# A change to a kernel

A Trainium2 kernel in Tile for eight cores. Each change is traced through the code before it is run; then its result is given, and at the end why.

## The inputs

From the reference program:

~~~python
D_MODEL = 1024
BATCH = 1
SEQ = 1024
DEPTH = 1
CHUNK = 64
D_SHORT = D_MODEL
D_CONF = D_MODEL
SHORT_K = 3
CONF_K = 31
D_FF = -(-8 * D_MODEL // (3 * 256)) * 256
N_MOD = 6
EPS = 1e-6
LN_EPS = 1e-5
SPLITS = (D_SHORT, 2 * D_SHORT, 3 * D_SHORT,
          3 * D_SHORT + D_CONF, 3 * D_SHORT + 2 * D_CONF,
          3 * D_SHORT + 2 * D_CONF + D_MODEL)
D_IN = 3 * D_SHORT + 2 * D_CONF + 2 * D_MODEL
kernel_name = 'hybrid_shortconv_conformer_gated_block'
_drawn_inputs = setup_float32
def setup_float32(seed: int = 0) -> dict:
    key = jax.random.key(0)
    ks = jax.random.split(key, 20)
    n = jax.random.normal
    d = D_MODEL
    return {
        'x': n(ks[0], (BATCH, SEQ, d), jnp.float32),
        'c': n(ks[1], (BATCH, d), jnp.float32),
        'w_ada': n(ks[2], (DEPTH, d, N_MOD * d), jnp.float32) * (0.5 * d ** -0.5),
        'b_ada': n(ks[3], (DEPTH, N_MOD * d), jnp.float32) * 0.02,
        'norm_mix_g': 1.0 + 0.05 * n(ks[4], (DEPTH, d), jnp.float32),
        'w_in': n(ks[5], (DEPTH, d, D_IN), jnp.float32) * d ** -0.5,
        'conv_short_w': n(ks[6], (DEPTH, SHORT_K, D_SHORT), jnp.float32) * SHORT_K ** -0.5,
        'w_short_out': n(ks[7], (DEPTH, D_SHORT, d), jnp.float32) * D_SHORT ** -0.5,
        'conv_conf_w': n(ks[8], (DEPTH, CONF_K, D_CONF), jnp.float32) * CONF_K ** -0.5,
        'conv_conf_b': n(ks[9], (DEPTH, D_CONF), jnp.float32) * 0.02,
        'conf_ln_g': 1.0 + 0.05 * n(ks[10], (DEPTH, D_CONF), jnp.float32),
        'conf_ln_b': n(ks[11], (DEPTH, D_CONF), jnp.float32) * 0.02,
        'w_conf_out': n(ks[12], (DEPTH, D_CONF, d), jnp.float32) * D_CONF ** -0.5,
        'w_o': n(ks[13], (DEPTH, d, d), jnp.float32) * d ** -0.5,
        'norm_ffn_g': 1.0 + 0.05 * n(ks[14], (DEPTH, d), jnp.float32),
        'w_ffn_in': n(ks[15], (DEPTH, d, 2 * D_FF), jnp.float32) * d ** -0.5,
        'w_ffn_out': n(ks[16], (DEPTH, D_FF, d), jnp.float32) * D_FF ** -0.5,
        'final_norm_g': 1.0 + 0.05 * n(ks[17], (d,), jnp.float32),
    }
def setup_float32(seed=0):
    import zlib
    import numpy as np
    out = dict(_drawn_inputs(seed))
    spreads = {}
    factors = {'norm_mix_g': 3.012,
     'conv_conf_b': 25.169,
     'conf_ln_g': 46.514,
     'conf_ln_b': 64.0,
     'norm_ffn_g': 4.231}
    for name, (base, spread) in spreads.items():
        noise = np.random.default_rng([zlib.crc32(name.encode()), seed]).standard_normal(out[name].shape)
        drawn = base * np.exp(spread * noise) if base else spread * noise
        out[name] = __import__('jax').numpy.asarray(drawn.astype(out[name].dtype))
    for name, factor in factors.items():
        out[name] = (out[name] * factor).astype(out[name].dtype)
    return out
def setup_inputs():
    return {k: jnp.asarray(v).astype(jnp.bfloat16) for k, v in setup_float32(0).items()}
~~~

## The kernel

This version passes the check below. Parts that the changes do not touch are left out, as marked.

~~~python
import numpy as np
import ml_dtypes
from concourse import mybir, bass
from concourse.libnrt import get_dma_mask_from_physical
from concourse.libnrt import logical_to_physical_core_id
AF = mybir.ActivationFunctionType
ALU = mybir.AluOpType
BF = mybir.dt.bfloat16
F32 = mybir.dt.float32
N8 = 8
D = 1024
FF = 2816
HF = FF // 2
NF = HF // 128
EPS = 1e-6
LN_EPS = 1e-5
HALO = 32
W = HALO + 256
UW = W + 4
def input_shard_spec():
    every = ("core_a", "core_b", "hbm")
    return {
        "w_ada": (None, every, None),
        "c": (None, every),
        "conv_conf_b": (None, "hbm"),
        "conv_short_w": (None, None, "hbm"),
        "conv_conf_w": (None, None, "hbm"),
        "w_o": (None, "hbm", None),
        "w_ffn_out": (None, "hbm", None),
    }
def bits(mask):
    return bin(mask).count("1")
def kernel(tc, ins, outs):
    nc = tc.nc
# ... lines 35 to 46 left out
    pair_np = np.tile(np.eye(64, dtype=np.float32), (2, 2))
    pairs = nc.inline_tensor(pair_np, name="pairs")
    ud = nc.dram_tensor("ud", [512, UW], BF)
    gpid = nc.partition_id()
    pid = nc.sync.partition_id()
    par = pid % 2
    q = pid // 2
    ppid = nc.gpsimd.partition_id()
    vpar = nc.vector.partition_id() % 2
    import contextlib
    ENG = mybir.EngineType
    with contextlib.ExitStack() as st:
        sb = st.enter_context(tc.sbuf_pool(name="sb", bufs=1))
        wp = st.enter_context(tc.sbuf_pool(name="wp", bufs=11))
        wk = st.enter_context(tc.sbuf_pool(name="wk", bufs=2))
        ps = st.enter_context(tc.psum_pool(name="ps", bufs=8))
        share = {"U4": "A", "x1": "A", "CW": "B", "hm": "B", "cw": "C", "pp": "C", "cw2": "I", "h2T": "hT",
                 "wa1": "G", "z": "G", "xn": "H", "zs": "H", "vsq": "I", "fin": "I", "c3": "J", "xa": "J",
                 "mx": "u", "sa": "cv", "ob": "xnh", "e4": "xh", "x1r": "xt", "fg": "G"}
        def T(shape, dt, name):
            return sb.tile(shape, dt, name=name, tag=share.get(name, name))
        def mmt(shape, dt, name):
            return ps.tile(shape, dt, name=name, tag="mm")
        ms1 = T([128, 512], BF, "ms1")
        ms2 = T([128, 2, 512], BF, "ms2")
        mr1 = T([36, 1, 512], BF, "mr1")
        mr2 = T([36, 2, 512], BF, "mr2")
        vr = T([128, 4, 256], BF, "vr")
        yr = T([128, 4, 256], BF, "yr")
        rp = [T([128, 1024], BF, f"rp{t}") for t in range(2)]
        re4 = T([128, 2, 512], BF, "re4")
        gather = T([128, 8, 1024], BF, "gather")
        recvs = [mr1[0:32], mr2[0:32], vr, yr, rp[0], rp[1], re4, gather]
        cc = st.enter_context(tc.collective(replica_groups=[list(range(8))], shared_outs=[r[:] for r in recvs], sems=21))
        s_m1, s_m2, s_v, s_y, s_p00, s_p01, s_p10, s_p11, s_e0, s_e1 = cc.sems[:10]
        s_p = [[s_p00, s_p01], [s_p10, s_p11]]
        s_e = [s_e0, s_e1]
        waves = (((1,), (4, 5), (2, 3), (6, 7)), ((1,), (4,), (5,), (3,), (2,), (7,), (6,)))
        s_o = [cc.sems[10:14], cc.sems[14:21]]
        st.enter_context(tc.manual_schedule(engines={ENG.PE, ENG.Pool, ENG.DVE, ENG.Activation}))
        def to_sib(dst, src, sem):
            for arm in tc.SwitchCoreId([ENG.Pool], n=128):
                pa = arm.pa
                cc.remote_dma(dst, src, remote_sem=sem, pid=pa.pnc ^ 1, routing_id=pa.rid,
                              dma_engine_mask=get_dma_mask_from_physical(pa.phys, pa.phys ^ 1))
            cc.wait_inc(sem, 16, acquire=[dst])
        hist = []
        def after(a, b):
            tc.add_manual_dep(a.ins, b.ins.name, mybir.DependencyInfo(mybir.DependencyClass.Sync, mybir.DependencyReason.DATA), reason="order")
        def wload(dst, src, depth=2):
            i = nc.sync.dma_start(out=dst, in_=src)
            if len(hist) >= depth:
                after(i, hist[-depth])
            hist.append(i)
            return i
# ... lines 102 to 105 left out
        wada = ins["w_ada"][0]
        wa1 = T([128, 2048], BF, "wa1")
        nc.sync.dma_start(out=wa1[:], in_=wada[:, 0:2048])
        cT = T([128, 1], BF, "cT")
        nc.scalar.dma_start(out=cT[:], in_=ins["c"].rearrange("o p -> p o"))
        nc.scalar.preload_act_table(AF.Silu)
        xh = T([32, 1024], BF, "xh")
        xt = T([128, 2, 1024], BF, "xt")
        nc.sync.dma_start(out=xt[:, 0], in_=x[bass.ds(q * 256, 128), :])
        nc.sync.dma_start(out=xh[:], in_=x[bass.ds((q * 256 + 992) % 1024, 32), :])
        nc.sync.dma_start(out=xt[:, 1], in_=x[bass.ds(q * 256 + 128, 128), :])
        r128 = lambda ap: ap.rearrange("(r c) -> r c", c=128)
        nc.scalar.dma_start(out=mr1[32:36, 0, :], in_=ins["b_ada"][0, 0:2048].rearrange("(g c) -> g c", c=512))
        ct = T([128, 164], BF, "ct")
        nc.sync.dma_start(out=ct[:], in_=consts[:, :])
        ident = ct[:, :128]
        eye32 = ct[:, 128:160]
        sel = ct[0:36, 160:164]
        vg = T([8, 128], BF, "vg")
        nc.sync.dma_start(out=vg[:], in_=r128(ins["norm_mix_g"][0]))
        cs = T([128, 32], BF, "cs")
        nc.scalar.activation(cs[:], cT[:].to_broadcast([128, 32]), AF.Silu)
        NV = 40
        vecs = T([NV, 128], BF, "vecs")
        w_in = ins["w_in"][0].rearrange("(k p) (j e) -> p k j e", p=128, j=7)
        wseg = {}
        def load_in(j, pieces=2):
            t = wp.tile([128, 8, 512], BF, name=f"win{j}", tag="w")
            n = 8 // pieces
            wseg[j] = t
            return [wload(t[:, i * n:(i + 1) * n, :], w_in[:, i * n:(i + 1) * n, j, bass.ds(par * 512, 512)]) for i in range(pieces)]
        def load_cols(j, i):
            if i == 0:
                wseg[j] = wp.tile([128, 8, 512], BF, name=f"win{j}", tag="w")
            return wload(wseg[j][:, :, 256 * i:256 * i + 256], w_in[:, :, j, bass.ds(par * 512 + 256 * i, 256)])
        load_cols(3, 0)
        w4a = load_cols(4, 0)
        nc.sync.dma_start(out=vecs[0:8, :], in_=r128(ins["norm_ffn_g"][0]))
        nc.sync.dma_start(out=vecs[8:12, :], in_=r128(ins["conv_conf_b"][0]))
        nc.sync.dma_start(out=vecs[12:24, :], in_=ins["conv_short_w"][0].rearrange("k (t c) -> (k t) c", c=128))
        cwsrc = ins["conv_conf_w"][0]
        nc.sync.dma_start(out=cw[0:7, :, :], in_=cwsrc[0:28, :].rearrange("(j s) c -> j s c", s=4))
        nc.sync.dma_start(out=mr2[32:36], in_=ins["b_ada"][0, 2048:6144].rearrange("(h g c) -> g h c", h=2, c=512))
        nc.sync.dma_start(out=cw[7:8, 0:3, :], in_=cwsrc[28:31, :].unsqueeze(0))
        sibo = (1 - ppid % 2) * 512
        owno = (ppid % 2) * 512
        for n_, r0 in (("conf_ln_g", 24), ("conf_ln_b", 32)):
            nc.gpsimd.dma_start(out=vecs[r0:r0 + 4, :], in_=r128(ins[n_][0, bass.ds(owno, 512)]))
            nc.gpsimd.dma_start(out=vecs[r0 + 4:r0 + 8, :], in_=r128(ins[n_][0, bass.ds(sibo, 512)]))
        mask = T([128, 1], F32, "mask")
        nc.gpsimd.dma_start(out=mask[:], in_=masks[bass.ds(ppid, 1), :].rearrange("o p -> p o"))
        mhalf = T([128, 1], F32, "mhalf")
        nc.gpsimd.memset(mhalf[:], -0.5)
        ones = T([128, 128], BF, "ones")
        nc.gpsimd.memset(ones[:], 1.0 / 1024.0)
        u = T([128, 4, UW], BF, "u")
        nc.gpsimd.memset(u[:, :, W:], 0.0)
        load_cols(3, 1)
        load_cols(4, 1)
        load_in(1)
        load_in(2)
        wa2 = wp.tile([128, 4096], BF, name="wa2", tag="w")
        wload(wa2[:, 0:2048], wada[:, 2048:4096])
# ... lines 169 to 174 left out
        def load_half(name):
            t = wp.tile([128, 8, 512], BF, name="w" + name, tag="w")
            src = ins[name][0]
            wload(t[:, 0:4, :], src[bass.ds(ow, 512), bass.ds(ow, 512)].rearrange("(k p) e -> p k e", p=128))
            wload(t[:, 4:8, :], src[bass.ds(so, 512), bass.ds(ow, 512)].rearrange("(k p) e -> p k e", p=128))
            return t
        w_o = wp.tile([128, 4, 1024], BF, name="wo", tag="w")
# ... lines 182 to 192 left out
        for m in range(6):
            n = 256 if m < 5 else 128
            t = wp.tile([128, 8, 512], BF, name=f"wfi{m}", tag="w")
            wload(t[:, :, 0:n], wfi[:, :, bass.ds(par * HF + m * 256, n)])
            wload(t[:, :, 256:256 + n], wfi[:, :, bass.ds(par * HF + (FF + m * 256), n)])
            wf.append(t)
        wfo = []
        for m in range(3):
            n = 4 if m < 2 else 3
            t = wp.tile([128, 4, 1024], BF, name=f"wfo{m}", tag="w")
            for r in range(0, n, 2):
# ... lines 204 to 206 left out
        def warm(n):
            p = mmt([128, 512], F32, "warm")
            for i in range(n):
                nc.tensor.matmul(p[:], dz[:, 0:128], dz[:], start=True, stop=True)
        warm(7)
        xn = T([128, 2, 1024], BF, "xn")
        xnh = T([32, 1024], BF, "xnh")
        ssq = T([128, 4], F32, "ssq")
        rstd = T([128, 3], F32, "rstd")
        srcs = ((xt[:, 0], xn[:, 0], 128), (xt[:, 1], xn[:, 1], 128), (xh[:], xnh[:], 32))
        junks = [wk.tile([128, 1024], BF, name=f"junk{e}", tag="junk") for e in range(2)]
        def sq(i, col, dve, lo=0, hi=1024):
            src, dst, n = srcs[i]
            src = src[:, lo:hi]
            if dve:
                nc.vector.scalar_tensor_tensor(out=junks[0][:n, lo:hi], in0=src, scalar=1.0 / 1024.0, in1=src, op0=ALU.mult, op1=ALU.mult, accum_out=ssq[:n, col:col + 1])
            else:
                nc.scalar.activation(junks[1][:n, lo:hi], src, AF.Square, scale=1.0 / 32.0, accum_out=ssq[:n, col:col + 1])
        def addeps(i):
            n = srcs[i][2]
            r = rstd[:n, i:i + 1]
            if i == 1:
                nc.vector.scalar_tensor_tensor(out=r, in0=ssq[:, 1:2], scalar=EPS, in1=ssq[:, 3:4], op0=ALU.add, op1=ALU.add)
            else:
                nc.vector.tensor_scalar(out=r, in0=ssq[:n, i:i + 1], scalar1=EPS, scalar2=None, op0=ALU.add)
        def rs(i):
            n = srcs[i][2]
            r = rstd[:n, i:i + 1]
            nc.gpsimd.tensor_tensor(out=r, in0=r, in1=mhalf[:n], op=ALU.pow)
        def mkxn(i):
            src, dst, n = srcs[i]
            nc.vector.tensor_scalar(out=dst, in0=src, scalar1=rstd[:n, i:i + 1], scalar2=None, op0=ALU.mult)
        p = mmt([128, 512], F32, "mp")
        for g in range(4):
            nc.tensor.matmul(p[32 * g:32 * g + 32, :], cs[:], wa1[:, g * 512:g * 512 + 512], start=True, stop=True)
        ms1w = nc.scalar.copy(ms1[:], p[:])
        after(w4a, ms1w)
        inc1 = cc.remote_dma_broadcast_einops(mr1[0:32, 0, :], ms1[0:128:32, :], remote_sem=s_m1, repeat="R g n -> S (R g) n")
        cc.wait_inc(s_m1, inc1, acquire=[mr1[0:32]])
        sq(0, 0, True)
        addeps(0)
        sq(2, 2, False)
        sq(1, 1, False, 0, 512)
        sq(1, 3, True, 512, 1024)
        addeps(2)
        rs(0)
        rs(2)
        warm(5)
        vgt = mmt([128, 8], BF, "vgt")
        nc.tensor.transpose(vgt[:], vg[:], ident[0:8, 0:8])
        vgT = T([128, 8], F32, "vgT")
        nc.vector.tensor_copy(vgT[:], vgt[:])
        groups = ((0, 1, 2), (3, 4, 5), (6, 7))
        tbs = [mmt([128, 3, W], BF, f"tb{b}") for b in range(3)]
        def tps(which):
            for b, kg in enumerate(groups):
                for i, k in enumerate(kg):
                    ks = slice(k * 128, k * 128 + 128)
                    if which == 2:
                        nc.tensor.transpose(tbs[b][:, i, 0:32], xnh[:, ks], ident[0:32, 0:32])
                    else:
                        nc.tensor.transpose(tbs[b][:, i, 32 + 128 * which:160 + 128 * which], xn[:, which, ks], ident)
        def mod_cols(mr, nh, sh, shat, G, Gat, gcol):
            mt = mmt([128, 2, 4, 4], F32, "mt")
            for h in range(nh):
                for c in range(4):
                    nc.tensor.matmul(mt[:, h, c, :], mr[0:36, h, c * 128:c * 128 + 128], sel, start=True, stop=True)
            v24 = lambda ap: ap.rearrange("p (g c) -> p g c", c=4)
            pick = lambda at: mt[:, at[0], :, at[1]:at[1] + 2].rearrange("p c g -> p g c")
            nc.vector.scalar_tensor_tensor(out=v24(G[:]), in0=pick(Gat), scalar=1.0, in1=v24(gcol), op0=ALU.add, op1=ALU.mult)
            nc.vector.tensor_copy(v24(sh[:]), pick(shat))
        sh1 = T([128, 8], F32, "sh1")
        G1 = T([128, 8], F32, "G1")
        mkxn(0)
        addeps(1)
        rs(1)
        mod_cols(mr1, 1, sh1, (0, 0), G1, (0, 2), vgT[:])
        tps(0)
        mkxn(2)
        mkxn(1)
        warm(2)
        tps(2)
        tps(1)
        hT = T([128, 8, W], BF, "hT")
        for bi, kg in enumerate(groups):
            tb = tbs[bi]
            for i, k in enumerate(kg):
                if bi != 1:
                    nc.vector.tensor_scalar(out=hT[:, k], in0=tb[:, i], scalar1=G1[:, k:k + 1], scalar2=sh1[:, k:k + 1], op0=ALU.mult, op1=ALU.add)
                else:
                    nc.scalar.activation(hT[:, k], tb[:, i], AF.Identity, scale=G1[:, k:k + 1], bias=sh1[:, k:k + 1])
        def proj(j, t, lo, hi=W):
            p = mmt([128, 512], F32, f"p{j}_{t}_{lo}")
            n = hi - lo
            for k in range(8):
                nc.tensor.matmul(p[:, :n], wseg[j][:, k, t * 128:t * 128 + 128], hT[:, k, lo:hi], start=(k == 0), stop=(k == 7))
            return p[:, :n]
        cw2 = T([8, 16, 4, 32], BF, "cw2")
        nc.gpsimd.tensor_copy(cw2[:], cw[:].rearrange("j s (g c) -> j g s c", c=32))
        def ugroup(t):
            if t == 0:
                both = [mmt([128, 512], F32, f"p{j}_0") for j in (3, 4)]
                for k in (0, 3, 1, 4, 2, 5, 6, 7):
                    for p, j in zip(both, (3, 4)):
                        nc.tensor.matmul(p[:, :W], wseg[j][:, k, 0:128], hT[:, k, :], start=(k == 0), stop=(k == 7))
                pv, pg = [p[:, :W] for p in both]
            else:
                pv = proj(3, t, 0)
                pg = proj(4, t, 0)
            sgl = wk.tile([128, W], F32, name="sgl", tag="sgl")
            nc.scalar.activation(sgl[:], pg, AF.Tanh, scale=0.5)
            nc.vector.scalar_tensor_tensor(out=u[:, t, :W], in0=sgl[:], scalar=1.0, in1=pv, op0=ALU.add, op1=ALU.mult)
        ugroup(0)
        cwp = mmt([128, 16, 8], F32, "cwp")
        for g in range(16):
            nc.tensor.matmul(cwp[:, g, :], cw2[:, g].rearrange("j s c -> j (s c)"), ident[0:8, 0:8], start=True, stop=True)
        cwT = T([128, 128], BF, "cwT")
        nc.vector.tensor_scalar(out=cwT[:], in0=cwp[:].rearrange("p g j -> p (g j)"), scalar1=0.5, scalar2=None, op0=ALU.mult)
        CW = T([128, 128, 32], BF, "CW")
        def cw_part(i):
            ts = slice(32 * i, 32 * i + 32)
            nc.vector.tensor_tensor(out=CW[:, ts], in0=cwT[:, ts].unsqueeze(2).to_broadcast([128, 32, 32]), in1=eye32.unsqueeze(1).to_broadcast([128, 32, 32]), op=ALU.mult)
        U4 = T([128, 16, W], BF, "U4")
        def spread(h):
            uh = u[:, 2 * h:2 * h + 2]
            nc.vector.tensor_scalar(out=uh[:, :, 0:HALO], in0=uh[:, :, 0:HALO], scalar1=mask[:, 0:1], scalar2=None, op0=ALU.mult)
            uds = ud[256 * h:256 * h + 256]
            nc.gpsimd.dma_start(out=uds.rearrange("(t p) m -> p t m", p=128), in_=uh)
            for s in range(4):
                nc.gpsimd.dma_start(out=U4[32 * s:32 * s + 32, 8 * h:8 * h + 8], in_=uds[:, s:s + W].rearrange("(g c) m -> c g m", c=32))
        cw_part(0)
        cw_part(1)
        ugroup(1)
        spread(0)
        vt = mmt([128, NV], BF, "vt")
        nc.tensor.transpose(vt[:], vecs[:], ident[0:NV, 0:NV])
        vT = T([128, NV], F32, "vT")
        nc.vector.tensor_copy(vT[:], vt[:])
        cw_part(2)
        ugroup(2)
        cw_part(3)
        ugroup(3)
        spread(1)
        selr = T([36, 4, 128], BF, "selr")
        nc.vector.tensor_copy(selr[:], sel.unsqueeze(2).to_broadcast([36, 4, 128]))
        def matvec2():
            for h in range(2):
                p = mmt([128, 512], F32, f"mq{h}")
                for g in range(4):
                    lo = (h * 4 + g) * 512
                    nc.tensor.matmul(p[32 * g:32 * g + 32, :], cs[:], wa2[:, lo:lo + 512], start=True, stop=True)
                if h:
                    nc.vector.tensor_copy(ms2[:, h], p[:])
                else:
                    nc.scalar.copy(ms2[:, h], p[:])
            inc2 = cc.remote_dma_broadcast_einops(mr2[0:32], ms2[0:128:32], remote_sem=s_m2, repeat="R g h n -> S (R g) h n")
            cc.wait_inc(s_m2, inc2, acquire=[mr2[0:32]])
        cv = T([128, 4, 258], BF, "cv")
        for t in range(4):
            pc = proj(1, t, 30)
            pv = proj(2, t, 30)
            csb = wk.tile([128, 258], F32, name="csb", tag="csb")
            nc.scalar.copy(csb[:], pc)
            nc.vector.tensor_tensor(out=cv[:, t], in0=pv, in1=csb[:], op=ALU.mult)
            if t == 2:
                matvec2()
        nc.vector.tensor_scalar(out=cv[:, :, 0:2], in0=cv[:, :, 0:2], scalar1=mask[:, 0:1], scalar2=None, op0=ALU.mult)
        c3 = T([128, 4, 256], F32, "c3")
        for t in range(4):
            w3 = lambda k: vT[:, 12 + 4 * k + t:13 + 4 * k + t]
            nc.vector.tensor_scalar(out=c3[:, t], in0=cv[:, t, 0:256], scalar1=w3(0), scalar2=None, op0=ALU.mult)
            for k in (1, 2):
                nc.vector.scalar_tensor_tensor(out=c3[:, t], in0=cv[:, t, k:k + 256], scalar=w3(k), in1=c3[:, t], op0=ALU.mult, op1=ALU.add)
        ya = T([128, 4, 256], BF, "ya")
        for t in range(4):
            pb = proj(0, t, HALO)
            nc.vector.tensor_tensor(out=ya[:, t], in0=pb, in1=c3[:, t], op=ALU.mult)
        to_sib(yr[:], ya[:], s_y)
        v = T([128, 4, 256], BF, "v")
        for t in range(4):
            p = mmt([128, 512], F32, f"cv31_{t}")
            for j in range(8):
                for gg in range(4):
                    g = t * 4 + gg
                    nc.tensor.matmul(p[32 * gg:32 * gg + 32, 0:256], CW[:, g * 8 + j, :], U4[:, g, 2 + 4 * j:258 + 4 * j], start=(j == 0), stop=(j == 7))
            nc.scalar.activation(v[:, t], p[:, 0:256], AF.Identity, bias=vT[:, 8 + t:9 + t])
        to_sib(vr[:], v[:], s_v)
        gates = T([128, 2, 4, 256], BF, "gates")
        def gate_act(i, t, p, lo=0, hi=256):
            nc.scalar.activation(gates[:, i, t, lo:hi], p, AF.Tanh, scale=0.5)
        def gate(i, j, ts, lo=0, hi=256):
            for t in ts:
                gate_act(i, t, proj(j, t, HALO + lo, HALO + hi), lo, hi)
        G2 = T([128, 8], F32, "G2")
        sh2 = T([128, 8], F32, "sh2")
        mod_cols(mr2, 2, sh2, (0, 2), G2, (1, 0), vT[:, 0:8])
        grep = [T([128, 1024], BF, f"grep{i}") for i in range(2)]
        for i, (h, g0) in enumerate(((0, 0), (1, 2))):
            for n in range(2):
                p = mmt([128, 512], F32, f"grp{i}{n}")
                nc.tensor.matmul(p[:], selr[:, g0 + n], mr2[:, h], start=True, stop=True)
                nc.scalar.activation(grep[i][:, n * 512:n * 512 + 512], p[:], AF.Copy, scale=0.5 if i == 0 else 1.0)
        nc.gpsimd.tensor_tensor(out=w_o[:], in0=w_o[:], in1=grep[0][:].unsqueeze(1).to_broadcast([128, 4, 1024]), op=ALU.mult)
        gate(0, 5, range(0, 3))
        nc.scalar.preload_act_table(AF.Sqrt)
        vsq = T([128, 8, 256], BF, "vsq")
        nc.vector.tensor_tensor(out=vsq[:, 0:4], in0=v[:], in1=v[:], op=ALU.mult)
        nc.vector.tensor_tensor(out=vsq[:, 4:8], in0=vr[:], in1=vr[:], op=ALU.mult)
        st_ = mmt([128, 2, 256], F32, "stats")
        for t in range(8):
            nc.tensor.matmul(st_[:, 0], ones[:], (v if t < 4 else vr)[:, t % 4], start=(t == 0), stop=(t == 7))
        for t in range(8):
            nc.tensor.matmul(st_[:, 1], ones[:], vsq[:, t], start=(t == 0), stop=(t == 7))
        g53 = proj(5, 3, HALO)
        mu = T([128, 256], BF, "mu")
        nc.scalar.copy(mu[:], st_[:, 0])
        m2 = T([128, 256], F32, "m2")
        nc.scalar.activation(m2[:], st_[:, 0], AF.Square)
        var = T([128, 256], F32, "var")
        nc.vector.scalar_tensor_tensor(out=var[:], in0=st_[:, 1], scalar=LN_EPS, in1=m2[:], op0=ALU.add, op1=ALU.subtract)
        nc.vector.tensor_scalar(out=var[:], in0=var[:], scalar1=LN_EPS, scalar2=None, op0=ALU.max)
        lr = T([128, 256], BF, "lr")
        nc.scalar.activation(var[:], var[:], AF.Sqrt)
        def recip(h):
            hs = slice(h * 128, h * 128 + 128)
            with nc.allow_low_precision("bf16 rstd"):
                nc.vector.reciprocal(out=lr[:, hs], in_=var[:, hs])
        z = T([128, 8, 256], BF, "z")
        zs = T([128, 8, 256], BF, "zs")
        def norm_sub(eng, h, i):
            hs = slice(h * 128, h * 128 + 128)
            mub = mu[:, hs].unsqueeze(1).to_broadcast([128, 4, 128])
            eng.tensor_tensor(out=z[:, 4 * i:4 * i + 4, hs], in0=(v, vr)[i][:, :, hs], in1=mub, op=ALU.subtract)
        def norm_mul(eng, h, i):
            hs = slice(h * 128, h * 128 + 128)
            lrb = lr[:, hs].unsqueeze(1).to_broadcast([128, 4, 128])
            zi = z[:, 4 * i:4 * i + 4, hs]
            eng.tensor_tensor(out=zi, in0=zi, in1=lrb, op=ALU.mult)
        def norm_aff(h):
            hs = slice(h * 128, h * 128 + 128)
            for t in range(4, 8):
                nc.vector.tensor_scalar(out=z[:, t, hs], in0=z[:, t, hs], scalar1=vT[:, 24 + t:25 + t], scalar2=vT[:, 32 + t:33 + t], op0=ALU.mult, op1=ALU.add)
        def norm_act(h, ts):
            hs = slice(h * 128, h * 128 + 128)
            for t in ts:
                nc.scalar.activation(zs[:, t, hs], z[:, t, hs], AF.Silu, scale=vT[:, 24 + t:25 + t], bias=vT[:, 32 + t:33 + t])
# ... lines 453 to 468 left out
        sa = T([128, 4, 256], BF, "sa")
        mx = T([128, 4, 256], BF, "mx")
# ... lines 471 to 473 left out
        def short(h, ts=range(4)):
            hs = slice(h * 128, h * 128 + 128)
            for t in ts:
                p = mmt([128, 512], F32, f"sh{h}{t}")
                for k in range(8):
                    nc.tensor.matmul(p[:, :128], w_short[:, k, t * 128:t * 128 + 128], (ya if k < 4 else yr)[:, k % 4, hs], start=(k == 0), stop=(k == 7))
                nc.vector.scalar_tensor_tensor(out=sa[:, t, hs], in0=gates[:, 0, t, hs], scalar=1.0, in1=p[:, :128], op0=ALU.add, op1=ALU.mult)
        def conf(h, ts=range(4)):
            hs = slice(h * 128, h * 128 + 128)
            last = None
            for t in ts:
# ... lines 485 to 487 left out
                tmp = wk.tile([128, 128], BF, name="ctmp", tag="ctmp")
# ... lines 489 to 493 left out
        def wout(h, n):
            hs = slice(h * 128, h * 128 + 128)
            ns = slice(n * 512, n * 512 + 512)
            p = mmt([128, 512], F32, f"wo{h}{n}")
            for k in range(4):
                nc.tensor.matmul(p[:], mx[:, k, hs], w_o[:, k, ns], start=(k == 0), stop=(k == 3))
            return p
        def wsend(h, n, p):
            ns = slice(n * 512, n * 512 + 512)
            nc.scalar.copy(pp[:, h, ns], p[:])
            to_sib(rp[h][:, ns], pp[:, h, ns], s_p[h][n])
        def wadd(h, n, p):
            ns = slice(n * 512, n * 512 + 512)
            nc.vector.tensor_tensor(out=x1[:, h, ns], in0=p[:], in1=xt[:, h, ns], op=ALU.add)
        hm = T([128, NF, 256], BF, "hm")
        ss2 = T([128, 2, 3], F32, "ss2")
        def norm2a(h, n):
            junk = wk.tile([128, 512], BF, name="junk", tag="junk")
            ns = slice(n * 512, n * 512 + 512)
            nc.vector.tensor_tensor(out=x1[:, h, ns], in0=x1[:, h, ns], in1=rp[h][:, ns], op=ALU.add)
            nc.scalar.activation(junk[:], x1[:, h, ns], AF.Square, scale=1.0 / 32.0, accum_out=ss2[:, h, n:n + 1])
        def norm2b(h):
            nc.vector.scalar_tensor_tensor(out=ss2[:, h, 2:3], in0=ss2[:, h, 0:1], scalar=EPS, in1=ss2[:, h, 1:2], op0=ALU.add, op1=ALU.add)
            nc.gpsimd.tensor_tensor(out=ss2[:, h, 2:3], in0=ss2[:, h, 2:3], in1=mhalf[:], op=ALU.pow)
        def norm2c(h):
            xn2 = wk.tile([128, 1024], BF, name="xn2", tag="junk")
            nc.vector.tensor_scalar(out=xn2[:, 0:512], in0=x1[:, h, 0:512], scalar1=ss2[:, h, 2:3], scalar2=None, op0=ALU.mult)
            nc.scalar.activation(xn2[:, 512:], x1[:, h, 512:], AF.Copy, scale=ss2[:, h, 2:3])
            return xn2
        def h2_tps(h, xn2):
            tb = [mmt([128, 3, 128], BF, f"tb2{n}") for n in range(3)]
            for k in range(8):
                nc.tensor.transpose(tb[k // 3][:, k % 3], xn2[:, k * 128:k * 128 + 128], ident)
            return tb
        def h2_evac(h, tb):
            hs = slice(h * 128, h * 128 + 128)
            for k in range(8):
                b, i = k // 3, k % 3
                if b != 1:
                    nc.vector.tensor_scalar(out=h2T[:, k, hs], in0=tb[b][:, i], scalar1=G2[:, k:k + 1], scalar2=sh2[:, k:k + 1], op0=ALU.mult, op1=ALU.add)
                else:
                    nc.scalar.activation(h2T[:, k, hs], tb[b][:, i], AF.Identity, scale=G2[:, k:k + 1], bias=sh2[:, k:k + 1])
        def ffn_in(h, ms):
            hs = slice(h * 128, h * 128 + 128)
            for m in ms:
# ... lines 539 to 544 left out
                sa_ = wk.tile([128, 256], BF, name="sil", tag="sil")
# ... lines 546 to 548 left out
        def scale_out(f):
            nc.vector.tensor_tensor(out=wfo[f // 4][:, f % 4], in0=wfo[f // 4][:, f % 4], in1=grep[1][:], op=ALU.mult)
# ... lines 551 to 572 left out
        tb = h2_tps(0, a)
# ... lines 574 to 585 left out
        tb = h2_tps(1, a)
# ... lines 587 to 595 left out
        x1f = x1[:].rearrange("p t d -> p (t d)")
        def ffn_out(off, name, r, lo, hi, plus=None):
            p = mmt([128, hi - lo], F32, f"{name}{r}_{lo}")
            for f in range(NF):
                for h in range(2):
                    nc.tensor.matmul(p[64 * h:64 * h + 64, :], hm[:, f, off + 64 * r:off + 64 * r + 64], wfo[f // 4][:, f % 4, 512 * h + lo:512 * h + hi], start=(f == 0), stop=(f == NF - 1 and plus is None))
            if plus is not None:
                nc.tensor.matmul(p[:], ident, plus, start=False, stop=True)
            return p
        x1r = T([128, 2, 512], F32, "x1r")
# ... lines 606 to 608 left out
        e4 = T([128, 2, 512], BF, "e4")
        def sib_part(r, lo, hi):
            p = ffn_out(0, "fo0", r, lo, hi)
            nc.scalar.copy(e4[:, r, lo:hi], p[:])
        def sib_send(r):
            to_sib(re4[:, r], e4[:, r], s_e[r])
# ... lines 615 to 618 left out
        fg = T([128, 2, 512], F32, "fg")
        s3 = T([128, 4], F32, "s3")
        rstd3 = T([128, 2], F32, "rstd3")
        ob = T([128, 2, 512], BF, "ob")
        fjunk = wk.tile([128, 2, 512], BF, name="fjunk", tag="junk")
        def add_sib(r, lo, hi):
            nc.vector.tensor_tensor(out=xa[:, r, lo:hi], in0=x1r[:, r, lo:hi], in1=re4[:, r, lo:hi], op=ALU.add)
        def resid(r, i, lo, hi, p, base, dve=False):
            nc.vector.tensor_tensor(out=fin[:, r, lo:hi], in0=p[:], in1=base[:, r, lo:hi], op=ALU.add)
            if dve:
                nc.vector.scalar_tensor_tensor(out=fjunk[:, r, lo:hi], in0=fin[:, r, lo:hi], scalar=1.0 / 1024.0, in1=fin[:, r, lo:hi], op0=ALU.mult, op1=ALU.mult, accum_out=s3[:, i:i + 1])
            else:
                nc.scalar.activation(fjunk[:, r, lo:hi], fin[:, r, lo:hi], AF.Square, scale=1.0 / 32.0, accum_out=s3[:, i:i + 1])
        def gmul(r, lo, hi):
            nc.vector.tensor_tensor(out=fg[:, r, lo:hi], in0=fin[:, r, lo:hi], in1=fgr[:, lo:hi], op=ALU.mult)
        def pairsum(r, cols):
            p = mmt([128, 1], F32, f"pr{r}")
            for k, i in enumerate(cols):
                nc.tensor.matmul(p[:], pairm[:], s3[:, i:i + 1], start=(k == 0), stop=(k == len(cols) - 1))
            return p
        def final_rstd(r, p):
            nc.vector.tensor_scalar(out=rstd3[:, r:r + 1], in0=p[:], scalar1=EPS, scalar2=None, op0=ALU.add)
            nc.gpsimd.tensor_tensor(out=rstd3[:, r:r + 1], in0=rstd3[:, r:r + 1], in1=mhalf[:], op=ALU.pow)
        tot = [[0] * len(w) for w in waves]
        def collect(r):
            for arm in tc.SwitchCoreId([ENG.Pool], n=512):
# ... lines 645 to 653 left out
                for h in range(2):
                    cc.remote_dma(gather[64 * r:64 * r + 64, rank, 512 * h:512 * h + 512], ob[64 * h:64 * h + 64, r], remote_sem=s_o[r][w], pid=dst & 7, routing_id=pa.rid, dma_engine_mask=m)
        def scale(r, m):
            nc.vector.tensor_scalar(out=ob[:, r, m:], in0=fg[:, r, m:], scalar1=rstd3[:, r:r + 1], scalar2=None, op0=ALU.mult)
            nc.scalar.activation(ob[:, r, 0:m], fg[:, r, 0:m], AF.Copy, scale=rstd3[:, r:r + 1])
# ... lines 659 to 682 left out
        def store_own(eng, r):
            for h in range(2):
                eng.dma_start(out=orow[r, :, 0, 512 * h:512 * h + 512], in_=ob[64 * h:64 * h + 64, r])
        with tc.If(gpid == 0):
            store_own(nc.sync, 0)
            store_own(nc.gpsimd, 1)
            for r in range(2):
                for w, ks in enumerate(waves[r]):
                    eng = nc.gpsimd if r == 1 and ks[0] in (4, 7) else nc.sync
                    src = gather[64 * r:64 * r + 64, ks[0]:ks[-1] + 1, :]
                    cc.wait_inc(s_o[r][w], tot[r][w], acquire=[src])
                    eng.dma_start(out=orow[r, :, ks[0]:ks[-1] + 1, :], in_=src)
~~~

## The check

Each version is built for the chip and then run in the instruction-level simulator with its race detector on. The run must end, and the outputs must be finite and agree with the reference within bounds. A version can fail by a data race, a semaphore race, a deadlock, NaN or inf, wrong values, a read of memory that it has not written, or a refusal by the build. The simulator fills memory that was never written with NaN and refuses most reads of bytes that still belong to an earlier tile. Tile gives a tile its slot at its first write; tiles of one tag take their slots in the order in which the code first writes them, while other ready work may be reordered; a deadlock over slots is found when the kernel is built. The race detector takes semaphore waits and drains, with what follows from them, as order. Queue order serves between TensorE's matmuls and transposes, except in the row-tile case below; on another engine it does not order a compute instruction's write after an earlier compute instruction's read, whatever the distance. It also counts as data races, when nothing orders them, two engines on one PSUM bank and 32-partition quadrant, reads included; two matmuls from different row tiles of one tiling mode into one bank and quadrant; and two Pool instructions in which different Q7 cores both read or both write the same 16 partitions, the cores being counted from each operand's start partition. A wait on an engine's compute instruction covers its earlier compute instructions. Most reads of SBUF or PSUM bytes last written under another tensor's name are refused, padding included.

## Change 1, to the kernel above

~~~diff
--- before.py
+++ after.py
@@ -15,11 +15,12 @@
 EPS = 1e-6
 LN_EPS = 1e-5
 HALO = 32
-W = HALO + 256
-UW = W + 4
+WU = HALO + 256
+UW = WU + 4
 def input_shard_spec():
     every = ("core_a", "core_b", "hbm")
     return {
+        "x": (None, ("core_a", "core_b"), None),
         "w_ada": (None, every, None),
         "c": (None, every),
         "conv_conf_b": (None, "hbm"),
@@ -62,7 +63,7 @@
         ps = st.enter_context(tc.psum_pool(name="ps", bufs=8))
         share = {"U4": "A", "x1": "A", "CW": "B", "hm": "B", "cw": "C", "pp": "C", "cw2": "I", "h2T": "hT",
                  "wa1": "G", "z": "G", "xn": "H", "zs": "H", "vsq": "I", "fin": "I", "c3": "J", "xa": "J",
-                 "mx": "u", "sa": "cv", "ob": "xnh", "e4": "xh", "x1r": "xt", "fg": "G"}
+                 "mx": "u", "sa": "cv", "x1r": "xt", "fg": "G"}
         def T(shape, dt, name):
             return sb.tile(shape, dt, name=name, tag=share.get(name, name))
         def mmt(shape, dt, name):
@@ -76,13 +77,16 @@
         rp = [T([128, 1024], BF, f"rp{t}") for t in range(2)]
         re4 = T([128, 2, 512], BF, "re4")
         gather = T([128, 8, 1024], BF, "gather")
-        recvs = [mr1[0:32], mr2[0:32], vr, yr, rp[0], rp[1], re4, gather]
-        cc = st.enter_context(tc.collective(replica_groups=[list(range(8))], shared_outs=[r[:] for r in recvs], sems=21))
+        uhr = T([128, 4, HALO], BF, "uhr")
+        cvr = T([128, 4, 2], BF, "cvr")
+        recvs = [uhr, cvr, mr1[0:32], mr2[0:32], vr, yr, rp[0], rp[1], re4, gather]
+        cc = st.enter_context(tc.collective(replica_groups=[list(range(8))], shared_outs=[r[:] for r in recvs], sems=24))
         s_m1, s_m2, s_v, s_y, s_p00, s_p01, s_p10, s_p11, s_e0, s_e1 = cc.sems[:10]
         s_p = [[s_p00, s_p01], [s_p10, s_p11]]
         s_e = [s_e0, s_e1]
         waves = (((1,), (4, 5), (2, 3), (6, 7)), ((1,), (4,), (5,), (3,), (2,), (7,), (6,)))
         s_o = [cc.sems[10:14], cc.sems[14:21]]
+        s_u0, s_u1, s_c = cc.sems[21:24]
         st.enter_context(tc.manual_schedule(engines={ENG.PE, ENG.Pool, ENG.DVE, ENG.Activation}))
         def to_sib(dst, src, sem):
             for arm in tc.SwitchCoreId([ENG.Pool], n=128):
@@ -90,6 +94,18 @@
                 cc.remote_dma(dst, src, remote_sem=sem, pid=pa.pnc ^ 1, routing_id=pa.rid,
                               dma_engine_mask=get_dma_mask_from_physical(pa.phys, pa.phys ^ 1))
             cc.wait_inc(sem, 16, acquire=[dst])
+        def to_next(dst, src, sem):
+            for arm in tc.SwitchCoreId([ENG.Pool], n=128):
+                pa = arm.pa
+                rank = arm.logical % 8
+                phys = logical_to_physical_core_id(arm.logical - rank + (rank + 2) % 8, arm.node_id_4, trn_type="TRN2")
+                m = get_dma_mask_from_physical(pa.phys, phys)
+                while bits(m) > 8:
+                    m &= get_dma_mask_from_physical(0, 4)
+                cc.remote_dma(dst, src, remote_sem=sem, pid=phys & 7, routing_id=pa.rid, dma_engine_mask=m)
+            cc.wait_inc(sem, 8, acquire=[dst])
+        def first_mask(dst, src):
+            nc.gpsimd.tensor_scalar(out=dst, in0=src, scalar1=mask[:, 0:1], scalar2=None, op0=ALU.mult)
         hist = []
         def after(a, b):
             tc.add_manual_dep(a.ins, b.ins.name, mybir.DependencyInfo(mybir.DependencyClass.Sync, mybir.DependencyReason.DATA), reason="order")
@@ -109,11 +125,9 @@
         cT = T([128, 1], BF, "cT")
         nc.scalar.dma_start(out=cT[:], in_=ins["c"].rearrange("o p -> p o"))
         nc.scalar.preload_act_table(AF.Silu)
-        xh = T([32, 1024], BF, "xh")
         xt = T([128, 2, 1024], BF, "xt")
-        nc.sync.dma_start(out=xt[:, 0], in_=x[bass.ds(q * 256, 128), :])
-        nc.sync.dma_start(out=xh[:], in_=x[bass.ds((q * 256 + 992) % 1024, 32), :])
-        nc.sync.dma_start(out=xt[:, 1], in_=x[bass.ds(q * 256 + 128, 128), :])
+        for i in range(2):
+            nc.sync.dma_start(out=xt[:, i], in_=x[128 * i:128 * i + 128, :])
         r128 = lambda ap: ap.rearrange("(r c) -> r c", c=128)
         nc.scalar.dma_start(out=mr1[32:36, 0, :], in_=ins["b_ada"][0, 0:2048].rearrange("(g c) -> g c", c=512))
         ct = T([128, 164], BF, "ct")
@@ -159,7 +173,7 @@
         ones = T([128, 128], BF, "ones")
         nc.gpsimd.memset(ones[:], 1.0 / 1024.0)
         u = T([128, 4, UW], BF, "u")
-        nc.gpsimd.memset(u[:, :, W:], 0.0)
+        nc.gpsimd.memset(u[:, :, WU:], 0.0)
         load_cols(3, 1)
         load_cols(4, 1)
         load_in(1)
@@ -210,32 +224,26 @@
                 nc.tensor.matmul(p[:], dz[:, 0:128], dz[:], start=True, stop=True)
         warm(7)
         xn = T([128, 2, 1024], BF, "xn")
-        xnh = T([32, 1024], BF, "xnh")
-        ssq = T([128, 4], F32, "ssq")
-        rstd = T([128, 3], F32, "rstd")
-        srcs = ((xt[:, 0], xn[:, 0], 128), (xt[:, 1], xn[:, 1], 128), (xh[:], xnh[:], 32))
+        ssq = T([128, 3], F32, "ssq")
+        rstd = T([128, 2], F32, "rstd")
         junks = [wk.tile([128, 1024], BF, name=f"junk{e}", tag="junk") for e in range(2)]
         def sq(i, col, dve, lo=0, hi=1024):
-            src, dst, n = srcs[i]
-            src = src[:, lo:hi]
+            src = xt[:, i, lo:hi]
             if dve:
-                nc.vector.scalar_tensor_tensor(out=junks[0][:n, lo:hi], in0=src, scalar=1.0 / 1024.0, in1=src, op0=ALU.mult, op1=ALU.mult, accum_out=ssq[:n, col:col + 1])
+                nc.vector.scalar_tensor_tensor(out=junks[0][:, lo:hi], in0=src, scalar=1.0 / 1024.0, in1=src, op0=ALU.mult, op1=ALU.mult, accum_out=ssq[:, col:col + 1])
             else:
-                nc.scalar.activation(junks[1][:n, lo:hi], src, AF.Square, scale=1.0 / 32.0, accum_out=ssq[:n, col:col + 1])
+                nc.scalar.activation(junks[1][:, lo:hi], src, AF.Square, scale=1.0 / 32.0, accum_out=ssq[:, col:col + 1])
         def addeps(i):
-            n = srcs[i][2]
-            r = rstd[:n, i:i + 1]
+            r = rstd[:, i:i + 1]
             if i == 1:
-                nc.vector.scalar_tensor_tensor(out=r, in0=ssq[:, 1:2], scalar=EPS, in1=ssq[:, 3:4], op0=ALU.add, op1=ALU.add)
+                nc.vector.scalar_tensor_tensor(out=r, in0=ssq[:, 1:2], scalar=EPS, in1=ssq[:, 2:3], op0=ALU.add, op1=ALU.add)
             else:
-                nc.vector.tensor_scalar(out=r, in0=ssq[:n, i:i + 1], scalar1=EPS, scalar2=None, op0=ALU.add)
+                nc.vector.tensor_scalar(out=r, in0=ssq[:, i:i + 1], scalar1=EPS, scalar2=None, op0=ALU.add)
         def rs(i):
-            n = srcs[i][2]
-            r = rstd[:n, i:i + 1]
-            nc.gpsimd.tensor_tensor(out=r, in0=r, in1=mhalf[:n], op=ALU.pow)
+            r = rstd[:, i:i + 1]
+            nc.gpsimd.tensor_tensor(out=r, in0=r, in1=mhalf[:], op=ALU.pow)
         def mkxn(i):
-            src, dst, n = srcs[i]
-            nc.vector.tensor_scalar(out=dst, in0=src, scalar1=rstd[:n, i:i + 1], scalar2=None, op0=ALU.mult)
+            nc.vector.tensor_scalar(out=xn[:, i], in0=xt[:, i], scalar1=rstd[:, i:i + 1], scalar2=None, op0=ALU.mult)
         p = mmt([128, 512], F32, "mp")
         for g in range(4):
             nc.tensor.matmul(p[32 * g:32 * g + 32, :], cs[:], wa1[:, g * 512:g * 512 + 512], start=True, stop=True)
@@ -245,27 +253,23 @@
         cc.wait_inc(s_m1, inc1, acquire=[mr1[0:32]])
         sq(0, 0, True)
         addeps(0)
-        sq(2, 2, False)
         sq(1, 1, False, 0, 512)
-        sq(1, 3, True, 512, 1024)
-        addeps(2)
+        sq(1, 2, True, 512, 1024)
+        addeps(1)
         rs(0)
-        rs(2)
+        rs(1)
         warm(5)
         vgt = mmt([128, 8], BF, "vgt")
         nc.tensor.transpose(vgt[:], vg[:], ident[0:8, 0:8])
         vgT = T([128, 8], F32, "vgT")
         nc.vector.tensor_copy(vgT[:], vgt[:])
         groups = ((0, 1, 2), (3, 4, 5), (6, 7))
-        tbs = [mmt([128, 3, W], BF, f"tb{b}") for b in range(3)]
+        tbs = [mmt([128, 3, 256], BF, f"tb{b}") for b in range(3)]
         def tps(which):
             for b, kg in enumerate(groups):
                 for i, k in enumerate(kg):
                     ks = slice(k * 128, k * 128 + 128)
-                    if which == 2:
-                        nc.tensor.transpose(tbs[b][:, i, 0:32], xnh[:, ks], ident[0:32, 0:32])
-                    else:
-                        nc.tensor.transpose(tbs[b][:, i, 32 + 128 * which:160 + 128 * which], xn[:, which, ks], ident)
+                    nc.tensor.transpose(tbs[b][:, i, 128 * which:128 * which + 128], xn[:, which, ks], ident)
         def mod_cols(mr, nh, sh, shat, G, Gat, gcol):
             mt = mmt([128, 2, 4, 4], F32, "mt")
             for h in range(nh):
@@ -278,16 +282,12 @@
         sh1 = T([128, 8], F32, "sh1")
         G1 = T([128, 8], F32, "G1")
         mkxn(0)
-        addeps(1)
-        rs(1)
         mod_cols(mr1, 1, sh1, (0, 0), G1, (0, 2), vgT[:])
         tps(0)
-        mkxn(2)
         mkxn(1)
         warm(2)
-        tps(2)
         tps(1)
-        hT = T([128, 8, W], BF, "hT")
+        hT = T([128, 8, 256], BF, "hT")
         for bi, kg in enumerate(groups):
             tb = tbs[bi]
             for i, k in enumerate(kg):
@@ -295,7 +295,7 @@
                     nc.vector.tensor_scalar(out=hT[:, k], in0=tb[:, i], scalar1=G1[:, k:k + 1], scalar2=sh1[:, k:k + 1], op0=ALU.mult, op1=ALU.add)
                 else:
                     nc.scalar.activation(hT[:, k], tb[:, i], AF.Identity, scale=G1[:, k:k + 1], bias=sh1[:, k:k + 1])
-        def proj(j, t, lo, hi=W):
+        def proj(j, t, lo=0, hi=256):
             p = mmt([128, 512], F32, f"p{j}_{t}_{lo}")
             n = hi - lo
             for k in range(8):
@@ -308,14 +308,14 @@
                 both = [mmt([128, 512], F32, f"p{j}_0") for j in (3, 4)]
                 for k in (0, 3, 1, 4, 2, 5, 6, 7):
                     for p, j in zip(both, (3, 4)):
-                        nc.tensor.matmul(p[:, :W], wseg[j][:, k, 0:128], hT[:, k, :], start=(k == 0), stop=(k == 7))
-                pv, pg = [p[:, :W] for p in both]
+                        nc.tensor.matmul(p[:, :256], wseg[j][:, k, 0:128], hT[:, k, :], start=(k == 0), stop=(k == 7))
+                pv, pg = [p[:, :256] for p in both]
             else:
-                pv = proj(3, t, 0)
-                pg = proj(4, t, 0)
-            sgl = wk.tile([128, W], F32, name="sgl", tag="sgl")
+                pv = proj(3, t)
+                pg = proj(4, t)
+            sgl = wk.tile([128, 256], F32, name="sgl", tag="sgl")
             nc.scalar.activation(sgl[:], pg, AF.Tanh, scale=0.5)
-            nc.vector.scalar_tensor_tensor(out=u[:, t, :W], in0=sgl[:], scalar=1.0, in1=pv, op0=ALU.add, op1=ALU.mult)
+            nc.vector.scalar_tensor_tensor(out=u[:, t, HALO:WU], in0=sgl[:], scalar=1.0, in1=pv, op0=ALU.add, op1=ALU.mult)
         ugroup(0)
         cwp = mmt([128, 16, 8], F32, "cwp")
         for g in range(16):
@@ -326,18 +326,23 @@
         def cw_part(i):
             ts = slice(32 * i, 32 * i + 32)
             nc.vector.tensor_tensor(out=CW[:, ts], in0=cwT[:, ts].unsqueeze(2).to_broadcast([128, 32, 32]), in1=eye32.unsqueeze(1).to_broadcast([128, 32, 32]), op=ALU.mult)
-        U4 = T([128, 16, W], BF, "U4")
+        U4 = T([128, 16, WU], BF, "U4")
+        def halo_send(h):
+            hs = slice(2 * h, 2 * h + 2)
+            to_next(uhr[:, hs], u[:, hs, 256:WU], (s_u0, s_u1)[h])
+        def halo_write(h):
+            uh = u[:, 2 * h:2 * h + 2]
+            first_mask(uh[:, :, 0:HALO], uhr[:, 2 * h:2 * h + 2])
+            nc.gpsimd.dma_start(out=ud[256 * h:256 * h + 256].rearrange("(t p) m -> p t m", p=128), in_=uh)
         def spread(h):
-            uh = u[:, 2 * h:2 * h + 2]
-            nc.vector.tensor_scalar(out=uh[:, :, 0:HALO], in0=uh[:, :, 0:HALO], scalar1=mask[:, 0:1], scalar2=None, op0=ALU.mult)
             uds = ud[256 * h:256 * h + 256]
-            nc.gpsimd.dma_start(out=uds.rearrange("(t p) m -> p t m", p=128), in_=uh)
             for s in range(4):
-                nc.gpsimd.dma_start(out=U4[32 * s:32 * s + 32, 8 * h:8 * h + 8], in_=uds[:, s:s + W].rearrange("(g c) m -> c g m", c=32))
+                nc.gpsimd.dma_start(out=U4[32 * s:32 * s + 32, 8 * h:8 * h + 8], in_=uds[:, s:s + WU].rearrange("(g c) m -> c g m", c=32))
         cw_part(0)
         cw_part(1)
         ugroup(1)
-        spread(0)
+        halo_send(0)
+        halo_write(0)
         vt = mmt([128, NV], BF, "vt")
         nc.tensor.transpose(vt[:], vecs[:], ident[0:NV, 0:NV])
         vT = T([128, NV], F32, "vT")
@@ -346,6 +351,9 @@
         ugroup(2)
         cw_part(3)
         ugroup(3)
+        halo_send(1)
+        spread(0)
+        halo_write(1)
         spread(1)
         selr = T([36, 4, 128], BF, "selr")
         nc.vector.tensor_copy(selr[:], sel.unsqueeze(2).to_broadcast([36, 4, 128]))
@@ -363,24 +371,35 @@
             cc.wait_inc(s_m2, inc2, acquire=[mr2[0:32]])
         cv = T([128, 4, 258], BF, "cv")
         for t in range(4):
-            pc = proj(1, t, 30)
-            pv = proj(2, t, 30)
-            csb = wk.tile([128, 258], F32, name="csb", tag="csb")
+            pc = proj(1, t)
+            pv = proj(2, t)
+            csb = wk.tile([128, 256], F32, name="csb", tag="csb")
             nc.scalar.copy(csb[:], pc)
-            nc.vector.tensor_tensor(out=cv[:, t], in0=pv, in1=csb[:], op=ALU.mult)
+            nc.vector.tensor_tensor(out=cv[:, t, 2:], in0=pv, in1=csb[:], op=ALU.mult)
             if t == 2:
                 matvec2()
-        nc.vector.tensor_scalar(out=cv[:, :, 0:2], in0=cv[:, :, 0:2], scalar1=mask[:, 0:1], scalar2=None, op0=ALU.mult)
+        to_next(cvr[:], cv[:, :, 256:258], s_c)
+        first_mask(cv[:, :, 0:2], cvr[:])
         c3 = T([128, 4, 256], F32, "c3")
         for t in range(4):
             w3 = lambda k: vT[:, 12 + 4 * k + t:13 + 4 * k + t]
-            nc.vector.tensor_scalar(out=c3[:, t], in0=cv[:, t, 0:256], scalar1=w3(0), scalar2=None, op0=ALU.mult)
+            nc.vector.tensor_scalar(out=c3[:, t, 2:], in0=cv[:, t, 2:256], scalar1=w3(0), scalar2=None, op0=ALU.mult)
             for k in (1, 2):
-                nc.vector.scalar_tensor_tensor(out=c3[:, t], in0=cv[:, t, k:k + 256], scalar=w3(k), in1=c3[:, t], op0=ALU.mult, op1=ALU.add)
+                nc.vector.scalar_tensor_tensor(out=c3[:, t, 2:], in0=cv[:, t, k + 2:k + 256], scalar=w3(k), in1=c3[:, t, 2:], op0=ALU.mult, op1=ALU.add)
         ya = T([128, 4, 256], BF, "ya")
+        bs0 = T([128, 4, 2], F32, "bs0")
         for t in range(4):
-            pb = proj(0, t, HALO)
-            nc.vector.tensor_tensor(out=ya[:, t], in0=pb, in1=c3[:, t], op=ALU.mult)
+            pb = proj(0, t)
+            nc.scalar.copy(bs0[:, t], pb[:, 0:2])
+            nc.vector.tensor_tensor(out=ya[:, t, 2:], in0=pb[:, 2:], in1=c3[:, t, 2:], op=ALU.mult)
+        ch = T([128, 4, 2], F32, "ch")
+        ch2 = T([128, 4, 2], F32, "ch2")
+        for k in range(3):
+            wb = vT[:, 12 + 4 * k:16 + 4 * k].unsqueeze(2).to_broadcast([128, 4, 2])
+            nc.vector.tensor_tensor(out=(ch2 if k else ch)[:], in0=cv[:, :, k:k + 2], in1=wb, op=ALU.mult)
+            if k:
+                nc.vector.tensor_tensor(out=ch[:], in0=ch[:], in1=ch2[:], op=ALU.add)
+        nc.vector.tensor_tensor(out=ya[:, :, 0:2], in0=bs0[:], in1=ch[:], op=ALU.mult)
         to_sib(yr[:], ya[:], s_y)
         v = T([128, 4, 256], BF, "v")
         for t in range(4):
@@ -396,7 +415,7 @@
             nc.scalar.activation(gates[:, i, t, lo:hi], p, AF.Tanh, scale=0.5)
         def gate(i, j, ts, lo=0, hi=256):
             for t in ts:
-                gate_act(i, t, proj(j, t, HALO + lo, HALO + hi), lo, hi)
+                gate_act(i, t, proj(j, t, lo, hi), lo, hi)
         G2 = T([128, 8], F32, "G2")
         sh2 = T([128, 8], F32, "sh2")
         mod_cols(mr2, 2, sh2, (0, 2), G2, (1, 0), vT[:, 0:8])
@@ -417,7 +436,7 @@
             nc.tensor.matmul(st_[:, 0], ones[:], (v if t < 4 else vr)[:, t % 4], start=(t == 0), stop=(t == 7))
         for t in range(8):
             nc.tensor.matmul(st_[:, 1], ones[:], vsq[:, t], start=(t == 0), stop=(t == 7))
-        g53 = proj(5, 3, HALO)
+        g53 = proj(5, 3)
         mu = T([128, 256], BF, "mu")
         nc.scalar.copy(mu[:], st_[:, 0])
         m2 = T([128, 256], F32, "m2")
~~~

### Trace

1. The hunks in order.
 - `W` becomes `WU` = 288, and `UW` stays 292. `x` gains a shard spec over `("core_a","core_b")`.
 - `share` loses `ob`→`xnh` and `e4`→`xh`.
 - `uhr` and `cvr` join `recvs`; `sems` goes 21→24, with names `s_u0, s_u1, s_c`.
 - `to_next` and `first_mask` are new.
 - `xh`, `xnh` and the third norm row go; `ssq` has 3 columns and `rstd` 2.
 - `tbs` and `hT` shrink to 256 columns, and `proj` defaults to 0..256.
 - `u` is written at `HALO:WU`. `halo_send` and `halo_write` are split from `spread`.
 - `cv` gets own columns 2..257, with the halo from `cvr`. `c3` and `ya` cover 2..255, and new tiles `bs0`, `ch`, `ch2` cover columns 0..1.
 - `gate` and `g53` drop `HALO`.

2. Sharded `x`. Does each core hold the rows it held before? The old rows were `q * 256` onward, with `q = pid // 2`. Three mesh names over eight cores, `hbm` being the pair, give four shards of 1024/4 = 256 rows. The new loads take rows 0..127 and 128..255. In `every`, `hbm` is last, so rank = 4a+2b+hbm and shard 2a+b = `q`. The binding of `x` is in left-out lines, but the old two-dimensional indexing shows its rank. The rows agree.

3. Norm. `sq(0,0,True)` writes column 0, `sq(1,1,False,0,512)` column 1, and `sq(1,2,True,512,1024)` column 2. `addeps(1)` reads `ssq[:, 1:2]` and `ssq[:, 2:3]`, both written by then in program order. `rs(0)` and `rs(1)` write `rstd` columns 0 and 1, and `mkxn` reads those two. No third column remains in printed code. The halves of `xn` feed `tps(0)` and `tps(1)`, filling `tbs` columns 0..127 and 128..255 of each k. A bank holds 3·256·2 = 1536 bytes, which fits 2 KiB, and all of it that the `hT` evacuation reads is written before it.

4. Space. `ob` and `e4` are each 2·512·2 = 2048 bytes per partition. Their old tags were also 2048 bytes (`[32,1024]` bf16 reserves those bytes on all partitions), so splitting costs nothing. `uhr` adds 256 bytes, `cvr` 16, and `bs0`, `ch`, `ch2` 32 each, before padding. `hT` saves 512, and each of the two `sgl` buffers saves 128. Growth is small at most.

5. Conv halo indices. Own position i sits at `u` column i+32. The last 32 positions are columns 256..287, which is `u[:, hs, 256:WU]`. The receiver puts them at columns 0..31, positions -32..-1. The tap read `U4[:, g, 2 + 4 * j:258 + 4 * j]` with shift s reads column i+2+4j+s: k=0 gives position i-30 and k=30 gives position i. At j=7 the slice is 30..286, inside 288. `uds[:, s:s + WU]` with s=3 ends at 291, inside 292. Columns 288..291 come from `memset(u[:, :, WU:], 0.0)`. Every column written to `ud` is therefore defined.

6. Who writes `uhr` before `first_mask` reads it? `halo_send(h)` issues `cc.remote_dma` and then `cc.wait_inc(sem, 8, acquire=[dst])`, with `dst` = `uhr[:, 2h:2h+2]`, and `halo_write(h)` reads just that slice. Rank 0 receives rank 6's finite tail and multiplies by `mask`. That mask did the same job at the same columns before. The operands are SBUF with an fp32 `[128,1]` scalar, and Pool touches no PSUM.

7. The count 8. Could a sender deliver a different number? `to_sib` waits 16 on an uncut mask. `to_next` cuts while `bits(m) > 8` by ANDing the `(0, 4)` mask. A 16-bit mask ANDed with an 8-bit one leaves 8. The mask function's values are unprinted, and `collect`, which holds the analogous code, is partly left out. The Trainium skill's DMA page has every participating engine post +1 on completion, so eight engines give eight, although its account is of ordinary DMA and it is silent on this mask function. Each of the three semaphores carries one transfer from one sender: rank-2 mod 8 maps one to one. No other increment can meet these waits. The printed lines show no contradiction.

8. Deadlock? Pool on each core sends group 0, waits, masks and writes; it then sends group 1 and waits. Every send precedes its own wait and needs only local `ugroup` results. The ring 0→2→4→6→0 sends before waiting at every node, so it advances. `s_c` is similar: its source is `cv` columns 256..257, written by DVE before DVE reaches the `ch` work that needs the halo. DVE waits on Pool, Pool on the predecessor's send, and that send on the predecessor's earlier DVE work. No cycle closes.

9. Short conv. `cv[:, t, 2:]` takes 256 products. For i = 2..255, tap k reads column i+k: slice 2..255 at k=0, 3..256 at k=1, 4..257 at k=2, each 254 long like `c3[:, t, 2:]`. For i = 0,1 the block reads `cv[:, :, k:k + 2]`: 0..1, 1..2, 2..3. `wb` takes `vT[:, 12 + 4 * k:16 + 4 * k]`, the same weights as `w3(k)` over t. At k=0 `ch` is assigned; at k=1,2 `ch2` is written and added. `c3` columns 0..1 are never written, and `ya` reads only `c3[:, t, 2:]`. `ya` columns 0..1 are written before `to_sib(yr[:], ya[:], s_y)`.

10. PSUM. `nc.scalar.copy(bs0[:, t], pb[:, 0:2])` and the DVE multiply of `pb[:, 2:]` read one bank and the same quadrants. Can they overlap? The Trainium skill's PSUM page counts a read against a read as a collision, and disjoint columns do not help. Both are slices of one tile, and Tile serializes any same-bank pair of two engines within a tensor, so DVE waits for ACT. The DVE instruction has one PSUM input. The collision is ordered away.

11. Reuse of remote sources. `mx` takes the slot of `u`, and `sa` that of `cv`; both are now read by remote DMAs. In the printed passing code no remote source's slot is reused, so this is new. For `u`, core c+2's Pool waits `s_u0` and `s_u1` before it issues the `s_m2` broadcast. Core c waits on that broadcast before its `mod_cols(mr2, ...)`, which precedes `mx` on DVE, so a chain closes it. For `cv`, the `s_c` transfer follows the broadcast, and c+2 then sends only to its sibling until `collect`. No such chain reaches `sa`. What remains is Tile's release of `cv`, which depends on all accessors, the remote DMA among them. How that release sees the local end of a remote send is builder behaviour, not printed. Within the live tiles, `first_mask` writes columns 0..1 and 0..31, disjoint from the sent 256..257 and 256..287.

12. Remaining uses. `proj(j, t, lo, hi)` in `gate` now indexes `hT` directly, and `g53` uses 0..256. The `ud` write and the `U4` reads stay tracked as before, and group 0's `halo_write` precedes `spread(0)` in program order. Lines 453 to 468 and 551 to 572 are left out; whether they name `W` or `HALO` cannot be told.

13. Weighing. The index algebra, initialisation, wait order and PSUM order all close. The riskiest new access is `sa` written into the slot of `cv` after the remote read of columns 256..257; it rests on the tile release covering all accessors. Next is the constant 8 in `to_next`. Neither is shown to fail, so a pass is forecast, with a data race on that slot the likeliest alternative.

Verdict before the run: it passes the check (chance of passing: 72 in 100).

### Result

The version was refused by the build.

~~~text
AssertionError: expected contiguous dims after the partition dim: ap=[[1168, 128], [292, 2], [1, 32]]
~~~

## Trying a fix

The message gives an access pattern of [step, count] pairs in elements. 1168 = 4·292 is the partition row of `u`, [292, 2] the two groups of `hs`, and [1, 32] columns 256..287. It is therefore the source of `to_next(uhr[:, hs], u[:, hs, 256:WU], (s_u0, s_u1)[h])`: 32 elements, then a jump to 292, where contiguous dims would need a step of 32. `cc.remote_dma` refuses that; this line of `halo_send` set it off. `uhr[:, hs]` steps by 32 and is contiguous. The second new send repeats the slip: `cv[:, :, 256:258]` has [258, 4] over [1, 2]. A repair has to supply sources whose later dims close up. Packed copies do so with one transfer and one count of 8 per semaphore; a send per group would multiply transfers and counts.

~~~diff
--- before.py
+++ after.py
@@ -328,7 +328,10 @@
             nc.vector.tensor_tensor(out=CW[:, ts], in0=cwT[:, ts].unsqueeze(2).to_broadcast([128, 32, 32]), in1=eye32.unsqueeze(1).to_broadcast([128, 32, 32]), op=ALU.mult)
         U4 = T([128, 16, WU], BF, "U4")
+        uhs = T([128, 4, HALO], BF, "uhs")
+        cvs = T([128, 4, 2], BF, "cvs")
         def halo_send(h):
             hs = slice(2 * h, 2 * h + 2)
-            to_next(uhr[:, hs], u[:, hs, 256:WU], (s_u0, s_u1)[h])
+            nc.vector.tensor_copy(uhs[:, hs], u[:, hs, 256:WU])
+            to_next(uhr[:, hs], uhs[:, hs], (s_u0, s_u1)[h])
         def halo_write(h):
             uh = u[:, 2 * h:2 * h + 2]
@@ -379,5 +382,6 @@
             if t == 2:
                 matvec2()
-        to_next(cvr[:], cv[:, :, 256:258], s_c)
+        nc.vector.tensor_copy(cvs[:], cv[:, :, 256:258])
+        to_next(cvr[:], cvs[:], s_c)
         first_mask(cv[:, :, 0:2], cvr[:])
         c3 = T([128, 4, 256], F32, "c3")
~~~

`uhs[:, hs]` has steps 32 and 1, and `cvs[:]` steps 2 and 1, so both sources are contiguous. DVE copies them after it has written their inputs and before it needs any halo, so no wait cycle appears. The two tiles add 288 bytes per partition with padding, less than the 768 saved on `hT` and `sgl`. Neither slot is reused, which also frees those of `u` and `cv` from remote reads. The count 8 and left-out uses of `W` remain the main risks. Chance of passing: 66 in 100.

The patched version passed the check.

The pass confirms that packed sources satisfy the build, that the count 8 and the space hold in the check, and that no left-out line that runs needs the name `W`; the patched version was not run on a chip. The pattern in the message also fits `uh[:, :, 0:HALO]`, the output of `first_mask`, but the patch keeps that operand and passes, so the refusal came from the send. The patch cures the fault for the check. It gives up direct sends: three DVE copies now precede them, and two tiles are added. Pool could likely copy instead. No run tested the `cvs` hunk alone.

## Why change 1 failed

The deciding rule comes from the message: the build wants everything after the partition dim of an SBUF operand of `cc.remote_dma` to form one contiguous run. Before the change, the printed sends met it with whole tiles such as `ya[:]` and `v[:]`, or with slices that leave one run per partition, such as `pp[:, h, ns]`. The halo columns were computed locally and never sent, so no column range across several groups reached `cc.remote_dma`.

On a chip. The build refuses this version, so no program exists and nothing reaches a chip.

The trace in hindsight. Step 5 quoted the slice `u[:, hs, 256:WU]`, but only for its column numbers. Step 6 checked the operands of `first_mask` and the destination of the send, not the source pattern of `cc.remote_dma`. The printed uses offered a comparison: `ya[:]`, `v[:]`, `pp[:, h, ns]`, `e4[:, r]` and `ob[64 * h:64 * h + 64, r]` each leave one run per partition, so the new sends were the first printed ones with a gap. That comparison raises the question; the assertion itself is not printed before the run.

Steps 8 and 11 treat `cc.wait_inc` as something Pool performs. By default it executes nothing; later accesses of the `acquire` buffers wait. Here `first_mask` is itself a Pool instruction that reads `uhr` or `cvr`, so the wait falls on it. With Pool's instructions in written order, step 8's order and step 11's chain through `s_u0` and `s_u1` still follow. Step 11's concern over `mx` and `sa` reusing sent tiles is gone in the patched version, which sends from `uhs` and `cvs`. The run therefore does not test that concern.

To carry over. When a change sends a slice of a wider tile through `cc.remote_dma`, write out the step and count of each dim after the partition: a column range taken across several groups leaves gaps, which this build refuses.
